# A change to a kernel

A Trainium2 kernel in raw Bass. Each change is traced through the code before it is run; then its result is given, and at the end why.

## The inputs

From the reference program:

~~~python
D_MODEL = 2048
BATCH = 1
SEQ = 512
DEPTH = 1
CHUNK = 64
HEAD_DIM = 128
SWA_Q_HEADS = 8
SWA_KV_HEADS = 2
SWA_GROUP = SWA_Q_HEADS // SWA_KV_HEADS
WINDOW = 128
WINDOW_CHUNKS = WINDOW // CHUNK
FOX_HEADS = 8
Q_BLOCK = 128
ROPE_THETA = 10000.0
D_FF = ((8 * D_MODEL // 3 + 255) // 256) * 256
EPS = 1e-6
NEG_INF = -1e30
SWA_Q_W = SWA_Q_HEADS * HEAD_DIM
SWA_KV_W = SWA_KV_HEADS * HEAD_DIM
FOX_W = FOX_HEADS * HEAD_DIM
IN_WIDTHS = (SWA_Q_W, SWA_KV_W, SWA_KV_W, FOX_W, FOX_W, FOX_W, FOX_HEADS, D_MODEL, D_MODEL)
IN_TOTAL = sum(IN_WIDTHS)
kernel_name = 'hybrid_swa_sink_fox_swiglu_adaln_block'
_drawn_inputs = setup_inputs
def setup_inputs(seed: int = 0) -> dict:
    key = jax.random.key(seed)
    ks = jax.random.split(key, 20)
    L, D = DEPTH, D_MODEL
    def nrm(k, shape, scale):
        return jax.random.normal(k, shape, jnp.float32) * scale
    return {
        'x': nrm(ks[0], (BATCH, SEQ, D), 1.0),
        'c': nrm(ks[1], (BATCH, D), 1.0),
        'w_ada': nrm(ks[2], (L, D, 6 * D), 0.5 * D ** -0.5),
        'b_ada': nrm(ks[3], (L, 6 * D), 0.01),
        'norm1_w': 1.0 + nrm(ks[4], (L, D), 0.02),
        'w_in': nrm(ks[5], (L, D, IN_TOTAL), D ** -0.5),
        'b_forget': 1.0 + nrm(ks[6], (L, FOX_HEADS), 0.5),
        'swa_q_norm_w': 1.0 + nrm(ks[7], (L, HEAD_DIM), 0.02),
        'swa_k_norm_w': 1.0 + nrm(ks[8], (L, HEAD_DIM), 0.02),
        'swa_sinks': nrm(ks[9], (L, SWA_Q_HEADS), 0.5),
        'fox_q_norm_w': 1.0 + nrm(ks[10], (L, HEAD_DIM), 0.02),
        'fox_k_norm_w': 1.0 + nrm(ks[11], (L, HEAD_DIM), 0.02),
        'w_o_swa': nrm(ks[12], (L, SWA_Q_W, D), SWA_Q_W ** -0.5),
        'w_o_fox': nrm(ks[13], (L, FOX_W, D), FOX_W ** -0.5),
        'w_out': nrm(ks[14], (L, D, D), D ** -0.5),
        'norm2_w': 1.0 + nrm(ks[15], (L, D), 0.02),
        'w_ffn_in': nrm(ks[16], (L, D, 2 * D_FF), D ** -0.5),
        'w_ffn_out': nrm(ks[17], (L, D_FF, D), D_FF ** -0.5),
    }
def setup_inputs(seed=0):
    import zlib
    import numpy as np
    out = dict(_drawn_inputs(seed))
    spreads = {}
    factors = {'b_ada': 5.848,
     'norm1_w': 8.0,
     'swa_q_norm_w': 8.0,
     'swa_k_norm_w': 8.0,
     'swa_sinks': 8.0,
     'fox_q_norm_w': 8.0,
     'fox_k_norm_w': 8.0,
     'norm2_w': 8.0}
    for name, (base, spread) in spreads.items():
        noise = np.random.default_rng([zlib.crc32(name.encode()), seed]).standard_normal(out[name].shape)
        drawn = base * np.exp(spread * noise) if base else spread * noise
        out[name] = __import__('jax').numpy.asarray(drawn.astype(out[name].dtype))
    for name, factor in factors.items():
        out[name] = (out[name] * factor).astype(out[name].dtype)
    return out
~~~

## The kernel

This version passes the check below. Parts that the changes do not touch are left out, as marked.

~~~python
from contextlib import ExitStack
import numpy as np
import concourse.bass as bass
from concourse import mybir
P = 128
ALU = mybir.AluOpType
ACT = mybir.ActivationFunctionType
F32 = mybir.dt.float32
F32R = mybir.dt.float32r
D = 2048
S = 512
TB = S // P
KD = D // P
DH = 128
# ... lines 15 to 31 left out
UK = 4
UN = 2 * P
RING = 4
LEAD = 3
GK = 2
G_N = KD // GK
RG = (4, 4, 4, 2, 2)
RG0 = (0, 4, 8, 12, 14)
R_SLOTS = 3
# ... lines 41 to 45 left out
C_R, C_N, C_I = B_R + B_N * (B_I - 1) + B_LAST, 4, D // UN
D_R, D_N, D_I = C_R + C_N * C_I, 8, D // UN // 2
E_R = D_R + D_N * D_I
STEP = KD // UK
# ... lines 50 to 54 left out
C_U = B_U + B_N * (B_I - 1) + B_LAST
D_U = C_U + 2 * C_N * C_I
HB = 2 * P
BLOCKS = 7
# ... lines 59 to 65 stand in the diff
    table = []
    for s in range(PAIRS):
        for g in range(PG):
            table.append((0, g, s, PAIRS))
    for g in range(PG, FG):
        for s in range(PAIRS):
            table.append((1, g, s, PAIRS))
# ... lines 73 to 80 stand in the diff
LAST_C = len(CHUNKS) - 1
Q_BASE = [sum(7 * g[3] for g in GROUPS[:i]) for i in range(NG)]
S_BASE = [sum(g[3] for g in GROUPS[:i]) for i in range(NG)]
STEPS = [(i, idx, d) for i in range(NG) for idx in range(7) for d in range(GROUPS[i][3])]
RING2 = 3
def step_no(i, idx, d):
    return Q_BASE[i] + idx * GROUPS[i][3] + d
def done_no(i, idx):
    return step_no(i, idx, GROUPS[i][3] - 1) + 1
ROWS0 = P + 3 * S + 2 * P
CONST_W = ROWS0 + 2 * S + HQ
def shape_constants():
    half = DH // 2
# ... lines 94 to 108 left out
def build_block(nc, x, c, w_ada, b_ada, norm1_w, w_in, b_forget, swa_q_norm_w, swa_k_norm_w,
                swa_sinks, fox_q_norm_w, fox_k_norm_w, w_o_swa, w_o_fox, w_out, norm2_w,
                w_ffn_in, w_ffn_out, consts, out):
    with ExitStack() as ctx:
        def sem(name):
            return ctx.enter_context(nc.semaphore(name))
        T = 4 * S
        arena_base = (nc.sbuf_base + 31) // 32 * 32
        arena_bytes = nc.sbuf_usable_end - arena_base
        def at(name, offset, cols, dt=F32):
            assert offset + 4 * cols <= arena_bytes, (name, offset, cols)
            return nc.alloc_sbuf_tensor_at(name, [P, cols], dt, offset=arena_base + offset)
        H = 0
        STORE = H + 2 * KD * T
        RAW = STORE + 36 * T
        WHI = RAW + RING * 4 * UK * UN
        WLO = WHI + RING * 4 * UK * UN
        SMALL = WLO + RING * 4 * UK * UN
        ONES = SMALL + 2400
        FORGET = ONES + 4 * P
# ... lines 129 to 157 left out
        mov = at("mov", H, PAIRS * 2 * CW, F32R)
        blocks_of = [at("blocks0", STORE + 24 * T, 8 * HB), at("blocks1", STORE + 28 * T, 8 * HB)]
        ht = at("ht", STORE + 32 * T, 2 * S)
        q12 = [at("q12_0", STORE + 34 * T, 2 * HB, F32R), at("q12_1", FORGET + 9 * T, 2 * HB, F32R)]
        u_stage = at("u_stage", STORE + 28 * T, 2 * CW, F32R)
        w_sum = [at("w_sum0", WHI + 14 * T, 4 * HB), at("w_sum1", FORGET + 7 * T, 4 * HB)]
# ... lines 164 to 179 stand in the diff
        small_all = at("small_all", SMALL, (ONES - SMALL) // 4)
        small, o = {}, 0
        for name, cols in (("ident", P), ("ones", P), ("mod", 6 * KD), ("bada", 6 * KD), ("vec", 52),
# ... lines 183 to 189 left out
        ident, ones, mod, bada, vec = (small[n] for n in ("ident", "ones", "mod", "bada", "vec"))
# ... lines 191 to 230 left out
        bank = [ctx.enter_context(nc.psum_tensor(f"bank{b}", [P, S], F32)) for b in range(8)]
        x_fm = nc.dram_tensor("x_fm", [KD, P, S], F32).ap()
        gate_fm = nc.dram_tensor("gate_fm", [2 * KD, P, S], F32).ap()
        y_fm = nc.dram_tensor("y_fm", [KD, P, S], F32).ap()
        u_fm = nc.dram_tensor("u_fm", [FG, BLOCKS, P, S], F32).ap()
        y_tm = nc.dram_tensor("y_tm", [TB, P, D], F32).ap()
        g2_row = nc.dram_tensor("g2_row", [1, D], F32).ap()
        raw_landed = [sem(f"raw_landed{s}") for s in range(RING)]
# ... lines 239 to 242 left out
        x_landed = [sem(f"x_landed{t}") for t in range(TB)]
        ones_set, vecs_turned, vecs_copied, cact_done = (
            sem("ones_set"), sem("vecs_turned"), sem("vecs_copied"), sem("cact_done"))
        chunk_landed = [sem(f"chunk_landed{j}") for j in range(R_SLOTS)]
        weights_ready = sem("weights_ready")
        g_landed = [sem("g_landed0"), sem("g_landed1")]
        x_squared, r_root, r_ready, diag_ready = (
            sem("x_squared"), sem("r_root"), sem("r_ready"), sem("diag_ready"))
        x_turned, xt_copied, xt_dve, x_spilled, xn_ready, xn_copied = (
            sem("x_turned"), sem("xt_copied"), sem("xt_dve"), sem("x_spilled"), sem("xn_ready"), sem("xn_copied"))
# ... lines 253 to 273 left out
        xr_landed = [sem("xr_landed0"), sem("xr_landed1")]
# ... lines 275 to 277 left out
        e_raw = [sem(f"e_raw{n}") for n in range(RING)]
        sums_done, hi_p, hi_s, lo_p, lo_s = sem("sums_done"), sem("hi_p"), sem("hi_s"), sem("lo_p"), sem("lo_s")
        e_unit, prod_done = sem("e_unit"), sem("prod_done")
        h2_blocks, h2_comb, h2_hi, q_ready = sem("h2_blocks"), sem("h2_comb"), sem("h2_hi"), sem("q_ready")
        ev_act, ev_dve = sem("ev_act"), sem("ev_dve")
        t_ready, h2_hi_t = sem("t_ready"), sem("h2_hi_t")
        sg_done, u_mul, u_comb, u_hi_done, u_ready, u_stored = (
# ... lines 285 to 291 stand in the diff
        w_oa_k = w_o_swa[0].rearrange("(t p) n -> p t n", p=P)
        w_of_k = w_o_fox[0].rearrange("(t p) n -> p t n", p=P)
# ... lines 294 to 297 left out
        out_tb = out[0].rearrange("(t p) n -> t p n", p=P)
        def tile(t, n, width=S):
            if isinstance(n, int):
                return t[:, n * width:(n + 1) * width]
            return t[:, bass.ds(n * width, width)]
# ... lines 303 to 310 left out
        after = {id(a): b for a, b in zip((ph_a, ph_b, ph_c), (ph_b, ph_c, ph_d))}
# ... lines 312 to 351 left out
        def chunk(c):
            w = RG[c // STEP] * P
            slot = c % R_SLOTS * RING * UK * UN
# ... lines 355 to 381 left out
        FIRST_SLOT = {1: 0, 2: 1, 4: 0, 5: 1, 6: 0, 7: 1}
        FIRST_AFTER = {3: 0, 4: 1, 5: 2, 6: 4, 7: 5}
# ... lines 384 to 405 stand in the diff
            if what == "t":
                return sums_done, n + d + 1
            if what == "r":
                return sums_done, n + steps + (d + 1 if d < steps - 1 else steps)
            if what == "q":
                return sums_done, n + 2 * steps + d + 1
            return sums_done, n + 3 * steps + d + 1
        def evicted(i, idx):
            first = sum(1 for g in GROUPS if g[0] == 0)
            if i < first and idx < 3:
                return ev_act, 2 * (FG - PG) + 2 * (3 * i + idx + 1)
# ... lines 417 to 431 stand in the diff
        swa_blocks = [list(range(max(qb - 1, 0), qb + 1)) for qb in range(TB)]
        def starts(blocks):
# ... lines 434 to 444 left out
        def _(sp):
            sp.dma_start(ident[:], consts[:, 0:P]).then_inc(const_landed, 16)
# ... lines 447 to 462 left out
            def load_first(p):
                k0 = p * GK
# ... lines 465 to 530 left out
            for v, (part, g, s, steps) in enumerate(UNITS):
                if v >= RING:
                    sp.wait_ge(lo_p, v - RING + 1)
                    if v - RING >= V0:
                        sp.wait_ge(sums_done, 3 * (v - RING - V0 + 1))
                dst = e_raw_slot(v).rearrange("p (k n) -> p k n", k=2)
                for half, c0 in enumerate((DFF + g * HB, g * HB)):
                    sp.dma_start(dst[:, :, half * HB:(half + 1) * HB],
                                 w_fi_k[:, 2 * s:2 * s + 2, c0:c0 + HB]).then_inc(e_raw[v % RING], 16)
            def load_w(i, d, k, n, dst, got):
# ... lines 541 to 591 stand in the diff
                if ks[0] == 0:
                    pe.wait_ge(lo_done, r + 1)
                whi, wlo = unit(w_hi, slot), unit(w_lo, slot)
                for k in ks:
                    if ready is not None:
                        pe.wait_ge(ready, reads(k0 + k))
                    for t, b in enumerate(banks):
# ... lines 599 to 603 left out
                        mm = nc.tensor.matmul(bank[b][:], lhsT=wlo[:, cols], rhs=xh, start=False, stop=last_k)
                if ks[-1] == UK - 1:
                    mm.then_inc(unit_done, 1)
            def cols_of_step(s):
                pe.wait_ge(ada_summed, s + 3)
                pe.wait_ge(col_copied, s + 1)
                for t in range(2):
                    mm = nc.tensor.matmul(bank[4][:, t:t + 1], lhsT=ada_sum[:, t * P:(t + 1) * P],
# ... lines 612 to 839 left out
            def plain_unit(v, g, s):
# ... lines 841 to 843 left out
                for k in range(2):
                    for part in range(2):
                        for t in range(2):
# ... lines 847 to 858 left out
                            else:
# ... lines 860 to 864 left out
                                mm = nc.tensor.matmul(b[:], lhsT=wl, rhs=later[0], start=False, stop=last,
# ... lines 866 to 869 left out
            for v, (part, g, s, steps) in enumerate(UNITS):
# ... lines 871 to 880 left out
                for idx, (bk, wb, qb) in enumerate(products):
# ... lines 882 to 884 left out
                    for t in range(2):
# ... lines 886 to 892 left out
                        mm = nc.tensor.matmul(dst, lhsT=wl, rhs=xh, start=False, stop=last, skip_group_check=True)
                    if last and idx < BLOCKS - 1:
# ... lines 895 to 902 stand in the diff
                        pe.wait_ge(ev_act, 2 * e + 1 + idx)
# ... lines 904 to 943 stand in the diff
                    x = piece(2 * d + s, u_piece)
# ... lines 945 to 951 stand in the diff
                        mm = nc.tensor.matmul(dst, lhsT=xl, rhs=tile(wh, s), start=False, stop=last, skip_group_check=True)
                mm.then_inc(e_unit, 1)
        @block.scalar
        def _(act):
            def split(ph, i, j, last):
                at_ = ahead(ph, i, j, last)
                if at_ is None:
                    return
                r, slot, use = numbers(*at_)
                act.wait_ge(raw_landed[slot], use * 32 + 32)
                act.wait_ge(unit_done, r - RING + 1)
                ws = numbers(at_[0], 0, at_[2])[0] % RING
                view = [unit(t, s) for t, s in ((w_raw, slot), (w_hi, ws))]
                nc.scalar.activation(view[1], view[0], ACT.Copy).then_inc(hi_done, 1)
# ... lines 966 to 1260 left out
            def evict(g):
# ... lines 1262 to 1265 left out
                nc.scalar.activation(blk(b0, 0, 2), bank[4][:], ACT.Copy).then_inc(ev_act, 1)
# ... lines 1267 to 1270 left out
            def u_high(g):
                act.wait_ge(u_comb, 3 * g + 3)
                if g == 0:
                    act.wait_ge(t_ready, PAIRS)
                else:
                    act.wait_ge(u_stored, 16 * g)
                nc.scalar.activation(u_stage[:].rearrange("p (b h n) -> p b h n", b=BLOCKS, h=2)[:, :, 0, :],
                                     blk(b0, 1, 7).rearrange("p (b n) -> p b n", b=BLOCKS), ACT.Copy).then_inc(u_hi_done, 1)
            def high_2(q):
# ... lines 1280 to 1287 stand in the diff
                    act.wait_ge(e_unit, NV + q - RING2 + 1)
                elif q == 1:
                    act.wait_ge(lo_s, NV - V0)
                else:
                    act.wait_ge(e_unit, NV - 2 if q == 0 else NV - 1)
                nc.scalar.activation(hi_ring[q % RING2][:], source[:], ACT.Copy).then_inc(hi_p, 1)
# ... lines 1294 to 1316 stand in the diff
            for s in range(PAIRS):
                high_p(2 * s + 2)
                if s + 1 < PAIRS:
# ... lines 1320 to 1348 left out
            for q, (i, idx, d) in enumerate(STEPS):
                if q >= RING2:
                    high_2(q)
                if q == RING2:
                    silu(FG - 1)
                if q == RING2 + 3:
# ... lines 1355 to 1362 stand in the diff
            def split(ph, i, j, last):
                at_ = ahead(ph, i, j, last)
                if at_ is None:
                    return
                r, slot, use = numbers(*at_)
# ... lines 1368 to 1370 left out
                v.tensor_tensor(lo, raw, hi.bitcast(F32), ALU.subtract).then_inc(lo_done, 1)
# ... lines 1372 to 1716 left out
            def evict(g, w):
# ... lines 1718 to 1731 left out
                v.tensor_tensor(c21, bank[3][:], c21, ALU.add).then_inc(ev_dve, 1)
                dve.wait_ge(e_unit, w + 1)
                dve.wait_ge(ev_dve, 7 * (g - PG) + 4)
                v.tensor_tensor(c12, bank[2][:], c12, ALU.subtract).then_inc(ev_dve, 1)
            def u_product(g):
                dve.wait_ge(ev_dve, 7 * (g - PG) + 6)
                for t in range(2):
                    dve.wait_ge(sg_done, 2 * g + t + 1)
                    dst = blk(b0, 2 - 2 * t, 2)
                    v.tensor_tensor(dst, blk(b0, 4 + 2 * t, 2), dst, ALU.mult).then_inc(u_mul, 1)
            def u_low(g):
                dve.wait_ge(u_hi_done, g + 1)
                stage = u_stage[:].rearrange("p (b h n) -> p b h n", b=BLOCKS, h=2)
                v.tensor_tensor(stage[:, :, 1, :], blk(b0, 1, 7).rearrange("p (b n) -> p b n", b=BLOCKS),
# ... lines 1746 to 1752 stand in the diff
            def form_t(i, d):
                dve.wait_ge(lo_p, NV + step_no(i, 0, d) + 1)
                dve.wait_ge(*y_landed_2(i, d))
# ... lines 1756 to 1801 stand in the diff
            low_p(1)
            h2_low(0)
            for s in range(PAIRS - 1):
# ... lines 1805 to 1831 left out
            for w in range(V0, NV):
# ... lines 1833 to 1860 left out
                g = ends(w - 4)
                if g is not None and 0 < g < FG:
                    u_low(g)
            for q, (i, idx, d) in enumerate(STEPS):
                last_d = GROUPS[i][3] - 1
                if q >= RING2:
                    low_2(q)
                if q == RING2:
                    u_product(FG - 1)
                    form_t(0, 0)
                    form_t(0, 1)
                if q == RING2 + 1:
                    dve.wait_ge(u_mul, 2 * FG)
                    comb_first(b0, u_comb, 3 * (FG - 1))
                if idx == 0 and d and q >= RING2:
                    form_t(i, d - 1)
# ... lines 1877 to 1885 left out
                if q == RING2 + 3:
                    u_low(FG - 1)
                if idx == 2:
# ... lines 1889 to 1900 stand in the diff
            g = nc.gpsimd
            pool.sem_inc(ada_summed, 2 + ADA0_STEPS)
# ... lines 1903 to 1912 left out
            def add_halves(s, accs, s_set):
                pool.wait_ge(ada_mac, s * (STEP * UK) + STEP * UK)
# ... lines 1915 to 1931 left out
            c0 = P + 2 * S
# ... lines 1933 to 1971 left out
            def residuals(i, last):
                for q in range(2):
                    pool.wait_ge(x2_done, 4 * i + 2 * q + 2)
                    pool.dma_start(xr[:, 2 * q * S:(2 * q + 2) * S].rearrange("p (k s) -> p k s", k=2),
                                   x_fm[bass.ds(4 * i + 2 * q, 2)].rearrange("k p s -> p k s")
                                   ).then_inc(xr_landed[q], 16)
                for q in range(2):
# ... lines 1979 to 1983 left out
                    pool.dma_start(y_fm[bass.ds(2 * d, 2)].rearrange("k p s -> p k s"),
                                   x2[:, bass.ds(2 * d * S, 2 * S)].rearrange("p (k s) -> p k s", k=2)
                                   ).then_inc(y_spilled, 16)
# ... lines 1987 to 2005 stand in the diff
                               u_stage[:].bitcast(F32).rearrange("p (b n) -> p b n", b=BLOCKS)).then_inc(u_stored, 16)
# ... lines 2007 to 2079 stand in the diff
def kernel(**inputs):
    import concourse.bacc as bacc
# ... lines 2082 to 2095 left out
~~~

## The check

Each version is built for the chip and then run in the instruction-level simulator with its race detector on. The run must end, and the outputs must be finite and agree with the reference within bounds. A version can fail by a data race, a semaphore race, a deadlock, NaN or inf, wrong values, a read of memory that it has not written, or a refusal by the build. The simulator fills memory that was never written with NaN and refuses most reads of bytes that still belong to an earlier tile. The race detector takes semaphore waits and drains, with what follows from them, as order. Queue order serves between TensorE's matmuls and transposes, except in the row-tile case below; on another engine it does not order a compute instruction's write after an earlier compute instruction's read, whatever the distance. It also counts as data races, when nothing orders them, two engines on one PSUM bank and 32-partition quadrant, reads included; two matmuls from different row tiles of one tiling mode into one bank and quadrant; and two Pool instructions in which different Q7 cores both read or both write the same 16 partitions, the cores being counted from each operand's start partition. A wait on an engine's compute instruction covers its earlier compute instructions. Most reads of SBUF or PSUM bytes last written under another tensor's name are refused, padding included.

## Change 1, to the kernel above

~~~diff
--- before.py
+++ after.py
@@ -59,7 +59,7 @@
 CW = BLOCKS * HB
 PAIRS = KD // 2
 FG = DFF // HB
-CHUNKS = (8, 8, 6)
+CHUNKS = (6, 8, 8)
 PG = 2
 V0 = PG * PAIRS
 def ffn_units():
@@ -73,8 +73,11 @@
     return table
 UNITS = ffn_units()
 NV = len(UNITS)
-assert sum(CHUNKS) == FG and CHUNKS[0] == PAIRS and all(n % 2 == 0 for n in CHUNKS)
-PRODUCTS = ((1, "b11", "a"), (3, "t", "c"), (5, "r", "a"), (2, "b21", "b"), (4, "q", "a"), (6, "b22", "c"), (0, "n", "a"))
+assert sum(CHUNKS) == FG and max(CHUNKS) == PAIRS and all(n % 2 == 0 for n in CHUNKS)
+PRODUCTS = ((1, "b11", "a"), (3, "t", "c"), (5, "r", "a"), (6, "b22", "c"), (4, "q", "a"), (2, "b21", "b"), (0, "n", "a"))
+Y11, Y22, Y12, Y21 = range(4)
+ADDED = {0: Y11, 1: Y22, 2: Y12, 3: Y12, 4: Y22, 5: Y11, 6: Y21}
+LAST_OF = {Y12: 3, Y22: 4, Y11: 5, Y21: 6}
 OG = D // (2 * S)
 GROUPS = [(c, n, sum(CHUNKS[:c]), CHUNKS[c] // 2) for c in range(len(CHUNKS)) for n in range(OG)]
 NG = len(GROUPS)
@@ -164,16 +167,14 @@
         w_slot = [at("w_slot0", WHI, 2 * CW, F32R), at("w_slot1", WHI + 7 * T, 2 * CW, F32R),
                   at("w_slot2", FORGET, 2 * CW, F32R)]
         xw = [at(f"xw{d}", RAW + 2 * d * T, 2 * S) for d in range(4)]
-        yw = [at(f"yw{d}", FORGET + (4 + 2 * d) * T if d < 3 else WHI, 2 * S) for d in range(4)]
-        zw = [at(f"zw{d}", (WHI + 2 * T, WHI + 4 * T, STORE + 24 * T, STORE + 26 * T)[d], 2 * S) for d in range(4)]
-        ww = [at(f"ww{d}", STORE + (32 + 2 * d) * T, 2 * S) for d in range(2)]
+        yw = [at(f"yw{d}", FORGET + (4 + 2 * d) * T if d < 3 else STORE + 24 * T, 2 * S) for d in range(4)]
+        zw = [at(f"zw{d}", WHI + 2 * d * T if d < 3 else STORE + 26 * T, 2 * S) for d in range(4)]
         hi_ring = [at(f"hi_ring{d}", (WHI + 8 * T, WHI + 12 * T, FORGET)[d], 2 * S, F32R) for d in range(RING2)]
         lo_ring = [at(f"lo_ring{d}", (WHI + 10 * T, WHI + 14 * T, FORGET + 2 * T)[d], 2 * S, F32R) for d in range(RING2)]
         y_t = [at(f"y_t{d}", (WHI + 6 * T, STORE + 28 * T, STORE + 30 * T)[d], 2 * S) for d in range(3)]
-        g2b = at("g2b", H + 42 * T, D)
-        x2t = [at(f"x2t{d}", H + (46 + 2 * d) * T, 2 * S) for d in range(4)]
-        scaled = at("scaled", H + 54 * T, 2 * S)
-        x2f = [at("x2f0", RAW + 6 * T, 2 * S), at("x2f1", WHI, 2 * S)]
+        x2f = at("x2f", STORE + 32 * T, 2 * S)
+        g2b = [at(f"g2b{d}", STORE + (34 + d) * T, S) for d in range(2)]
+        scaled = yw[0]
         xr = at("xr", STORE + 24 * T, 4 * S)
         sq2 = at("sq2", STORE + 28 * T, 2 * S)
         sumsq = at("sumsq", STORE + 30 * T, S)
@@ -285,7 +286,7 @@
             sem("sg_done"), sem("u_mul"), sem("u_comb"), sem("u_hi_done"), sem("u_ready"), sem("u_stored"))
         mov_landed = [sem(f"mov_landed{n}") for n in range(PAIRS)]
         y_landed = [sem(f"y_landed{n}") for n in range(3)]
-        mov_rest, y_stored, g2_moved = sem("mov_rest"), [sem(f"y_stored{n}") for n in range(3)], sem("g2_moved")
+        y_stored, g2_out, g2_got = [sem(f"y_stored{n}") for n in range(3)], sem("g2_out"), sem("g2_got")
         gate_mul, gated, last_steps, out_stored = sem("gate_mul"), sem("gated"), sem("last_steps"), sem("out_stored")
         w_in_k = w_in[0].rearrange("(t p) n -> p t n", p=P)
         w_ada_k = w_ada[0].rearrange("(t p) n -> p t n", p=P)
@@ -384,22 +385,22 @@
         NORM_BANKS = (0, 1, 2, 3, 5, 6, 7)
         COLS_AMONG = {3: 1, 7: 2, 10: 3, 13: 4}
         FILL = (18, 4, 7, 0, 0)
-        TOKENS = (TB // 2, 0, TB // 2, 0)
-        Y_COLS = (0, 1, 1, 0)
+        TOKENS = {Y11: TB // 2, Y22: 0, Y12: TB // 2, Y21: 0}
+        Y_COLS = {Y11: 0, Y22: 1, Y12: 1, Y21: 0}
         PAIR_A, PAIR_B, PAIR_C = ((7, 0), (3, 2)), (5, 1), (6, 4)
         def pair(i, name):
             return {"a": PAIR_A[i % 2], "b": PAIR_B, "c": PAIR_C}[name]
         def piece(s, q):
             return mov[:, s * 2 * CW + q * 2 * HB:s * 2 * CW + (q + 1) * 2 * HB]
         def x_landed_2(i, d):
-            return e_raw[d], 32 * NV // RING + 16 * (i + 1)
+            before = sum(1 for g in GROUPS[:i] if g[3] > d)
+            return e_raw[d], 32 * NV // RING + 16 * (before + 1)
         def y_landed_2(i, d):
-            return raw_landed[d], 32 * ((D_U + 2 * D_N * D_I) // RING) + 16 * (i + 1)
-        def z_landed_2(i, d):
-            return x_landed[d], 16 * (i + 2)
-        def w_landed_2(i, d):
-            m = S_BASE[i] + d
-            return g_landed[m % 2], 32 * (G_N // 2) + 16 * (m // 2 + 1)
+            before = sum(1 for g in GROUPS[:i] if g[3] > d)
+            return raw_landed[d], 32 * ((D_U + 2 * D_N * D_I) // RING) + 16 * (before + 1)
+        def z_landed_2(i, d, half):
+            before = sum(1 for g in GROUPS[:i] if g[3] > d)
+            return x_landed[d], 16 * (2 * before + half + 2)
         def formed(i, what, d):
             n = 3 * (NV - V0) + 4 * S_BASE[i]
             steps = GROUPS[i][3]
@@ -417,15 +418,33 @@
             if i < first:
                 return ev_dve, 7 * (FG - PG) + 2 * (4 * i + idx - 2)
             return ev_dve, 7 * (FG - PG) + 2 * (4 * first + 7 * (i - first) + idx + 1)
-        def y_place(r, dram):
-            i, e = divmod(r, 4)
+        def y_place(i, e, dram):
             n0 = (GROUPS[i][1] * 2 + Y_COLS[e]) * S
             return dram[TOKENS[e]:TOKENS[e] + 2, :, n0:n0 + S].rearrange("t p n -> p t n")
-        def landed_no(r):
-            return 16 * (r // 3 - (3, 3, 2)[r % 3] + 1)
-        def gated_no(r):
-            m = r - 4 * (NG - OG)
-            return m + 1 if m < 4 * OG - 2 else {4 * OG - 1: 4 * OG - 1, 4 * OG - 2: 4 * OG}[m]
+        def y_slot(i, e):
+            if e in (Y12, Y21):
+                return 2, 2 * i + (e == Y21)
+            return (i + (e == Y22)) % 2, i
+        def y_at(i, e):
+            return y_t[y_slot(i, e)[0]]
+        def y_free(i, e):
+            slot, use = y_slot(i, e)
+            return y_stored[slot], 16 * use
+        def y_got(i, e):
+            slot, use = y_slot(i, e)
+            return y_landed[slot], 16 * (use - (2 * OG if slot == 2 else OG) + 1)
+        def gated_no(i, e):
+            return 4 * (i - NG + OG) + (Y12, Y22, Y11, Y21).index(e) + 1
+        def turns(i, idx, d):
+            if i == NG - 1 and (idx, d) == (6, GROUPS[i][3] - 1):
+                return [(i, Y21)]
+            if d:
+                return []
+            if i == NG - 1 and idx == 0:
+                return [(i - 1, Y21)]
+            return [(i, e) for e, at_ in ((Y12, 3), (Y22, 4), (Y11, 6)) if idx == at_]
+        def residual_got(i, e):
+            return chunk_landed[0], 32 * len(range(0, STEP * len(RG), R_SLOTS)) + 16 * gated_no(i, e)
         def two(t):
             return t[:].rearrange("p (t n) -> p t n", t=2)
         fox_blocks = [list(range(qb + 1)) for qb in range(TB)]
@@ -541,51 +560,47 @@
                 c, g, p0, steps = GROUPS[i]
                 t0, c0 = 2 * (p0 + 2 * d) + k, (2 * g + n) * S
                 sp.dma_start(two(dst), w_fo_k[:, t0:t0 + 3:2, c0:c0 + S]).then_inc(got, 16)
-            def load_b21(i, d):
-                m = S_BASE[i] + d
-                if m >= 2:
-                    before = (i, d - 2) if d >= 2 else (i - 1, GROUPS[i - 1][3] - 2 + d)
-                    sp.wait_ge(*formed(before[0], "n", before[1]))
-                elif m == 0:
-                    sp.wait_ge(u_stored, 16 * FG)
-                load_w(i, d, 1, 0, ww[m % 2], g_landed[m % 2])
-            for d in range(4):
+            def load_b21(i):
+                for d in range(GROUPS[i][3]):
+                    sp.wait_ge(lo_p, NV + step_no(i, 3, d) + 1)
+                    load_w(i, d, 1, 0, zw[d], x_landed[d])
+            for d in range(GROUPS[0][3]):
                 sp.wait_ge(lo_p, NV - RING + d + 1)
                 sp.wait_ge(sums_done, 3 * (NV - RING + d - V0 + 1))
                 load_w(0, d, 0, 0, xw[d], e_raw[d])
-            for d in range(4):
-                if d in (0, 3):
-                    sp.wait_ge(e_unit, NV - 1 if d == 0 else NV)
+            sp.wait_ge(e_unit, NV - 1)
+            for d in range(GROUPS[0][3]):
                 load_w(0, d, 0, 1, yw[d], raw_landed[d])
-            for d in range(4):
-                if d == 2:
+            sp.wait_ge(e_unit, NV)
+            for d in range(GROUPS[0][3]):
+                load_w(0, d, 1, 1, zw[d], x_landed[d])
+            load_b21(0)
+            for i in range(1, NG):
+                new = range(GROUPS[i - 1][3], GROUPS[i][3])
+                if new:
                     sp.wait_ge(u_ready, FG)
-                load_w(0, d, 1, 1, zw[d], x_landed[d])
-            load_b21(0, 0)
-            load_b21(0, 1)
-            for i in range(NG):
-                for d in range(2, GROUPS[i][3]):
-                    load_b21(i, d)
-                if i + 1 == NG:
-                    break
-                for d in range(GROUPS[i + 1][3]):
-                    sp.wait_ge(lo_p, NV + step_no(i, 4, d) + 1)
-                    load_w(i + 1, d, 0, 1, yw[d], raw_landed[d])
-                for d in range(GROUPS[i + 1][3]):
-                    sp.wait_ge(lo_p, NV + step_no(i, 5, d) + 1)
-                    load_w(i + 1, d, 1, 1, zw[d], x_landed[d])
-                for d in range(GROUPS[i + 1][3]):
-                    sp.wait_ge(lo_p, NV + step_no(i, 6, d) + 1)
-                    load_w(i + 1, d, 0, 0, xw[d], e_raw[d])
-                for d in range(2):
-                    load_b21(i + 1, d)
-            c0 = (GROUPS[NG - 1][1] * 2 + Y_COLS[3]) * S
+                    sp.wait_ge(lo_p, NV)
+                    sp.wait_ge(sums_done, 3 * (NV - V0))
+                for d in range(GROUPS[i][3]):
+                    if d not in new:
+                        sp.wait_ge(lo_p, NV + step_no(i - 1, 4, d) + 1)
+                    load_w(i, d, 0, 1, yw[d], raw_landed[d])
+                for d in range(GROUPS[i][3]):
+                    if d not in new:
+                        sp.wait_ge(*formed(i - 1, "n", d))
+                    load_w(i, d, 1, 1, zw[d], x_landed[d])
+                for d in range(GROUPS[i][3]):
+                    if d not in new:
+                        sp.wait_ge(lo_p, NV + step_no(i - 1, 6, d) + 1)
+                    load_w(i, d, 0, 0, xw[d], e_raw[d])
+                load_b21(i)
+            c0 = (GROUPS[NG - 1][1] * 2 + Y_COLS[Y21]) * S
             for t in range(2):
                 sp.wait_ge(last_steps, 3 + t)
-                sp.dma_start(out_tb[TOKENS[3] + t][:, c0:c0 + S], tile(y_t[(4 * NG - 1) % 3], t)).then_inc(out_stored, 16)
+                sp.dma_start(out_tb[TOKENS[Y21] + t][:, c0:c0 + S], tile(y_at(NG - 1, Y21), t)).then_inc(out_stored, 16)
             sp.wait_ge(out_stored, 16 * 2)
-            for d in range(3):
-                sp.wait_ge(y_stored[d], 16 * len(range(d, 4 * NG - 1, 3)))
+            for slot, uses in enumerate((NG, NG, 2 * NG - 1)):
+                sp.wait_ge(y_stored[slot], 16 * uses)
         @block.tensor
         def _(pe):
             def gemm(r, slot, hi, lo, k0, banks, first, last, ready=None, reads=None, ks=range(UK)):
@@ -895,8 +910,8 @@
                         mm.then_inc(prod_done, 1)
                 mm.then_inc(e_unit, 1)
             def banks_free(i, idx):
-                if idx in (2, 4, 5, 6):
-                    pe.wait_ge(*evicted(i, {2: 0, 4: 2, 5: 1, 6: 4}[idx]))
+                if idx in (2, 3, 4, 6):
+                    pe.wait_ge(*evicted(i, {2: 0, 3: 1, 4: 2, 6: 4}[idx]))
                 elif i == 0:
                     e = FG - 1 - PG
                     if idx < 2:
@@ -904,40 +919,47 @@
                     if idx:
                         pe.wait_ge(ev_dve, 7 * e + (3 if idx == 1 else 2))
                 elif idx:
-                    pe.wait_ge(*evicted(i - 1, {1: 5, 3: 3}[idx]))
+                    pe.wait_ge(*evicted(i - 1, {1: 3, 5: 5}[idx]))
+                    if idx == 5 and GROUPS[i][0] == LAST_C:
+                        pe.wait_ge(gated, gated_no(i, Y12))
                 elif i == 1:
                     pe.wait_ge(ev_dve, 7 * (FG - PG))
                 else:
                     pe.wait_ge(*evicted(i - 2, 6))
                     if i == NG - 1:
-                        pe.wait_ge(xt_copied, 2 * TB + 4)
+                        pe.wait_ge(gated, gated_no(i - 1, Y11))
+            def spare(i, e):
+                return PAIR_B if e in (Y12, Y21) else PAIR_A[(i + 1) % 2]
             def turn_residual(i, e):
-                m = 4 * (i - NG + OG) + e
-                spare = PAIR_A[(i + 1) % 2]
-                if e == 0:
+                if e == Y12:
+                    pe.wait_ge(*evicted(i - 1, 5))
+                    if i > NG - OG:
+                        pe.wait_ge(gated, gated_no(i - 1, Y21))
+                elif e == Y22:
                     pe.wait_ge(*evicted(i - 1, 6))
+                elif e == Y11:
+                    pe.wait_ge(gated, gated_no(i, Y22))
                 else:
-                    pe.wait_ge(xt_copied, 2 * TB + m)
-                pe.wait_ge(xr_landed[m % 2], 16 * (D_I + m // 2 + 1))
+                    pe.wait_ge(*evicted(i, 5))
+                pe.wait_ge(*residual_got(i, e))
                 for t in range(2):
                     for k in range(4):
-                        mm = nc.tensor.transpose(bank[spare[t]][:, k * P:(k + 1) * P],
-                                                 x2f[m % 2][:, k * HB + t * P:k * HB + (t + 1) * P], ident[:])
+                        mm = nc.tensor.transpose(bank[spare(i, e)[t]][:, k * P:(k + 1) * P],
+                                                 x2f[:, k * HB + t * P:k * HB + (t + 1) * P], ident[:])
                 mm.then_inc(x_turned, 1)
             for q, (i, idx, d) in enumerate(STEPS):
                 c, n, p0, steps = GROUPS[i]
                 u_piece, _, name = PRODUCTS[idx]
+                if c == LAST_C:
+                    for j, e in turns(i, idx, d):
+                        turn_residual(j, e)
                 if d == 0:
                     banks_free(i, idx)
-                    if c > 0 and n == 0:
-                        pe.wait_ge(mov_landed[idx], 16 * (c + 1))
-                    if c == LAST_C and 2 <= idx < 6:
-                        turn_residual(i, idx - 2)
+                    if c > 0 and n == 0 or i == 0 and idx >= 3:
+                        pe.wait_ge(mov_landed[idx], 16 * (c + (1 if idx < 3 else 2)))
                 if i == 0 and idx == 0:
                     pe.wait_ge(mov_landed[2 * d], 16)
                     pe.wait_ge(mov_landed[2 * d + 1], 16)
-                if i == 0 and idx == 1 and d == steps - 1:
-                    pe.wait_ge(mov_rest, 32)
                 pe.wait_ge(lo_p, NV + q + 1)
                 wh, wl = hi_ring[q % RING2], lo_ring[q % RING2]
                 for s in range(2):
@@ -945,7 +967,7 @@
                     for t in range(2):
                         xh, xl = x[:, t * P:(t + 1) * P], x[:, HB + t * P:HB + (t + 1) * P]
                         dst = bank[pair(i, name)[t]][:]
-                        first = d == 0 and s == 0 and idx in (0, 1, 3)
+                        first = d == 0 and s == 0 and idx in (0, 1, 5)
                         last = d == steps - 1 and s == 1
                         nc.tensor.matmul(dst, lhsT=xh, rhs=tile(wh, s), start=first, stop=False, skip_group_check=True)
                         nc.tensor.matmul(dst, lhsT=xh, rhs=tile(wl, s), start=False, stop=False, skip_group_check=True)
@@ -1280,8 +1302,8 @@
                 i, idx, d = STEPS[q]
                 m = S_BASE[i] + d
                 source, ready = {"b11": (xw[d], x_landed_2(i, d)), "t": (xw[d], formed(i, "t", d)),
-                                 "r": (xw[d], formed(i, "r", d)), "b21": (ww[m % 2], w_landed_2(i, d)),
-                                 "q": (yw[d], formed(i, "q", d)), "b22": (zw[d], z_landed_2(i, d)),
+                                 "r": (xw[d], formed(i, "r", d)), "b21": (zw[d], z_landed_2(i, d, 1)),
+                                 "q": (yw[d], formed(i, "q", d)), "b22": (zw[d], z_landed_2(i, d, 0)),
                                  "n": (xw[d], formed(i, "n", d))}[PRODUCTS[idx][1]]
                 act.wait_ge(*ready)
                 if q >= RING2:
@@ -1294,23 +1316,24 @@
             def begin_y(i, idx):
                 if GROUPS[i][0] or idx >= 3:
                     return
-                r = 4 * i + (0, 1, 2)[idx]
                 act.wait_ge(e_unit, NV + done_no(i, idx))
-                if r >= 3:
-                    act.wait_ge(y_stored[r % 3], 16 * (r // 3))
-                elif r:
+                if i:
+                    act.wait_ge(*y_free(i, ADDED[idx]))
+                elif idx:
                     act.wait_ge(u_stored, 16 * FG)
                 for t in range(2):
-                    nc.scalar.activation(tile(y_t[r % 3], t), bank[pair(i, PRODUCTS[idx][2])[t]][:], ACT.Copy
+                    nc.scalar.activation(tile(y_at(i, ADDED[idx]), t), bank[pair(i, PRODUCTS[idx][2])[t]][:], ACT.Copy
                                          ).then_inc(ev_act, 1)
-            def copy_residual(i, e):
-                m = 4 * (i - NG + OG) + e
-                act.wait_ge(x_turned, 4 * TB + m + 1)
-                if m >= 4:
-                    act.wait_ge(gated, m - 3)
-                for t in range(2):
-                    op = nc.scalar.activation(tile(x2t[m % 4], t), bank[PAIR_A[(i + 1) % 2][t]][:], ACT.Copy)
-                op.then_inc(xt_copied, 1)
+            def load_residual(i, e):
+                n = gated_no(i, e)
+                if n == 1:
+                    act.wait_ge(u_stored, 16 * FG)
+                else:
+                    act.wait_ge(x_turned, 4 * TB + n - 1)
+                k0 = (GROUPS[i][1] * 2 + Y_COLS[e]) * 4
+                act.dma_start(x2f[:].rearrange("p (k n) -> p k n", k=4),
+                              y_fm[k0:k0 + 4, :, TOKENS[e] * P:TOKENS[e] * P + HB].rearrange("k p n -> p k n")
+                              ).then_inc(residual_got(i, e)[0], 16)
             high_p(1)
             h2_block(0)
             h2_high(0)
@@ -1355,8 +1378,13 @@
                     u_high(FG - 1)
                 if d == 2 and (idx or i):
                     begin_y(*((i, idx - 1) if idx else (i - 1, 6)))
-                if GROUPS[i][0] == LAST_C and d == 0 and idx >= 3:
-                    copy_residual(i, idx - 3)
+                if i == NG - OG and idx == 0 and d == 0:
+                    load_residual(i, Y12)
+                if GROUPS[i][0] == LAST_C and d == GROUPS[i][3] - 1:
+                    for j, e in turns(i, idx, 0):
+                        n = gated_no(j, e)
+                        if n < 4 * OG:
+                            load_residual(NG - OG + n // 4, (Y12, Y22, Y11, Y21)[n % 4])
         @block.vector
         def _(dve):
             v = nc.vector
@@ -1746,7 +1774,7 @@
                                 stage[:, :, 0, :].bitcast(F32), ALU.subtract).then_inc(u_ready, 1)
             def low_2(q):
                 i, idx, d = STEPS[q]
-                source = {"b21": ww[(S_BASE[i] + d) % 2], "q": yw[d], "b22": zw[d]}.get(PRODUCTS[idx][1], xw[d])
+                source = {"b21": zw[d], "q": yw[d], "b22": zw[d]}.get(PRODUCTS[idx][1], xw[d])
                 dve.wait_ge(hi_p, NV + q + 1)
                 v.tensor_tensor(lo_ring[q % RING2][:], source[:], hi_ring[q % RING2][:].bitcast(F32), ALU.subtract
                                 ).then_inc(lo_p, 1)
@@ -1756,46 +1784,58 @@
                 v.tensor_tensor(xw[d][:], yw[d][:], xw[d][:], ALU.subtract).then_inc(sums_done, 1)
             def form_r(i, d):
                 dve.wait_ge(lo_p, NV + step_no(i, 1, d) + 1)
-                dve.wait_ge(*z_landed_2(i, d))
+                dve.wait_ge(*z_landed_2(i, d, 0))
                 v.tensor_tensor(xw[d][:], zw[d][:], xw[d][:], ALU.add).then_inc(sums_done, 1)
             def form_q(i, d):
                 dve.wait_ge(*formed(i, "t", d))
                 v.tensor_tensor(yw[d][:], zw[d][:], yw[d][:], ALU.add).then_inc(sums_done, 1)
             def form_n(i, d):
-                dve.wait_ge(lo_p, NV + step_no(i, 3, d) + 1)
-                v.tensor_tensor(xw[d][:], ww[(S_BASE[i] + d) % 2][:], xw[d][:], ALU.subtract).then_inc(sums_done, 1)
+                dve.wait_ge(lo_p, NV + step_no(i, 5, d) + 1)
+                v.tensor_tensor(xw[d][:], zw[d][:], xw[d][:], ALU.subtract).then_inc(sums_done, 1)
             def add_y(i, idx):
-                e = {0: 0, 1: 1, 2: 2, 3: 0, 4: 1, 5: 2, 6: 3}[idx]
-                r, c = 4 * i + e, GROUPS[i][0]
+                e, c = ADDED[idx], GROUPS[i][0]
                 if c == 0 and idx < 3:
                     return
                 dve.wait_ge(e_unit, NV + done_no(i, idx))
-                if c == 0 and idx < 6:
-                    dve.wait_ge(*evicted(i, e))
-                elif c == 0:
-                    if r >= 3:
-                        dve.wait_ge(y_stored[r % 3], 16 * (r // 3))
-                elif idx in (0, 1, 2, 6):
-                    dve.wait_ge(y_landed[r % 3], landed_no(r))
+                if idx in (3, 4, 5):
+                    dve.wait_ge(*evicted(i, {3: 2, 4: 1, 5: 0}[idx]))
+                elif c:
+                    dve.wait_ge(*y_got(i, e))
                 else:
-                    dve.wait_ge(*evicted(i, e))
+                    dve.wait_ge(*y_free(i, e))
                 for t in range(2):
-                    y, src = tile(y_t[r % 3], t), bank[pair(i, PRODUCTS[idx][2])[t]][:]
+                    y, src = tile(y_at(i, e), t), bank[pair(i, PRODUCTS[idx][2])[t]][:]
                     if c == 0 and idx == 6:
                         v.tensor_copy(y, src).then_inc(ev_dve, 1)
                     else:
                         v.tensor_tensor(y, src, y, ALU.add).then_inc(ev_dve, 1)
+            def gate_2(i, e):
+                if (i, e) == (NG - 1, Y21):
+                    dve.wait_ge(*y_got(i, e))
+                else:
+                    dve.wait_ge(*evicted(i, LAST_OF[e]))
+                dve.wait_ge(g2_got, 16 * (2 * (i - NG + OG) + Y_COLS[e] + 1))
+                v.tensor_tensor(two(y_at(i, e)), two(y_at(i, e)), g2b[Y_COLS[e]][:, None, :].to_broadcast([P, 2, S]),
+                                ALU.mult).then_inc(gate_mul, 1)
+            def add_residual(i, e):
+                dve.wait_ge(gate_mul, gated_no(i, e))
+                dve.wait_ge(x_turned, 4 * TB + gated_no(i, e))
+                for t in range(2):
+                    b = (PAIR_B if e in (Y12, Y21) else PAIR_A[(i + 1) % 2])[t]
+                    op = v.tensor_tensor(tile(y_at(i, e), t), bank[b][:], tile(y_at(i, e), t), ALU.add)
+                op.then_inc(gated, 1)
             def add_last():
                 i = NG - 1
-                g2 = g2b[:, (GROUPS[i][1] * 2 + Y_COLS[3]) * S:(GROUPS[i][1] * 2 + Y_COLS[3] + 1) * S]
+                add_residual(i, Y11)
+                gate_2(i, Y21)
+                add_residual(i, Y21)
                 dve.wait_ge(e_unit, NV + done_no(i, 6))
-                dve.wait_ge(g2_moved, 32)
                 for t in range(2):
-                    v.tensor_tensor(tile(scaled, t), bank[pair(i, "a")[t]][:], g2, ALU.mult).then_inc(last_steps, 1)
-                dve.wait_ge(gated, gated_no(4 * NG - 1))
+                    v.tensor_tensor(tile(scaled, t), bank[pair(i, "a")[t]][:], g2b[0][:], ALU.mult).then_inc(last_steps, 1)
+                dve.wait_ge(gated, gated_no(i, Y21))
                 for t in range(2):
                     dve.wait_ge(last_steps, t + 1)
-                    y = tile(y_t[(4 * NG - 1) % 3], t)
+                    y = tile(y_at(i, Y21), t)
                     v.tensor_tensor(y, tile(scaled, t), y, ALU.add).then_inc(last_steps, 1)
             h2_scale(0, 0)
             h2_scale(0, 1)
@@ -1889,12 +1929,18 @@
                     if d == 0:
                         form_r(i, last_d)
                     form_q(i, d)
-                if idx == 3 and d:
+                if idx == 5 and d:
                     form_n(i, d - 1)
-                if idx == 4 and d == 0:
+                if idx == 6 and d == 0:
                     form_n(i, last_d)
-                if d == 2 and (idx or i):
-                    add_y(*((i, idx - 1) if idx else (i - 1, 6)))
+                j, before = (i, idx - 1) if idx else (i - 1, 6)
+                if d == 2 and j >= 0:
+                    add_y(j, before)
+                if j >= 0 and GROUPS[j][0] == LAST_C and before >= 3 and d == last_d:
+                    gate_2(j, ADDED[before])
+                j, before = (i, idx - 2) if idx >= 2 else (i - 1, idx + 5)
+                if j >= 0 and GROUPS[j][0] == LAST_C and before >= 3 and d == 0:
+                    add_residual(j, ADDED[before])
             add_last()
         @block.gpsimd
         def _(pool):
@@ -1987,19 +2033,16 @@
             each(pool, D_I, residuals)
             pool.wait_ge(mod_ready, 3 * KD + 1)
             pool.dma_start(g2_row.rearrange("a (k p) -> p (a k)", p=P), mod[:, 5 * KD:6 * KD],
-                           allow_slow_non_contiguous=True).then_inc(g2_moved, 16)
+                           allow_slow_non_contiguous=True).then_inc(g2_out, 16)
             def load_first_mov(s):
                 pool.wait_ge(e_unit, NV - PAIRS + s + 1)
                 dst = mov[:, s * 2 * CW:(s + 1) * 2 * CW].bitcast(F32).rearrange("p (b n) -> p b n", b=BLOCKS)
                 src = u_fm[s].rearrange("b p n -> p b n")
-                if s < PAIRS - 1:
-                    pool.dma_start(dst, src).then_inc(mov_landed[s], 16)
-                else:
-                    b = PRODUCTS[0][0]
-                    pool.dma_start(dst[:, b:b + 1], src[:, b:b + 1]).then_inc(mov_landed[s], 16)
-                    for k in range(b):
-                        pool.dma_start(dst[:, k:k + 1], src[:, k:k + 1]).then_inc(mov_rest, 16)
-                    pool.dma_start(dst[:, b + 1:BLOCKS], src[:, b + 1:BLOCKS]).then_inc(mov_rest, 16)
+                pool.dma_start(dst[:, 1:6:2], src[:, 1:6:2]).then_inc(mov_landed[s], 16)
+            def load_mov(c, idx):
+                size, p0, b = CHUNKS[c], sum(CHUNKS[:c]), PRODUCTS[idx][0]
+                dst = mov[:, 0:size * 2 * CW].bitcast(F32).rearrange("p (s b n) -> p s b n", s=size, b=BLOCKS)[:, :, b, :]
+                pool.dma_start(dst, u_fm[p0:p0 + size, b].rearrange("s p n -> p s n")).then_inc(mov_landed[idx], 16)
             def store_u(k):
                 pool.wait_ge(u_ready, k + 1)
                 pool.dma_start(u_fm[k].rearrange("b p n -> p b n"),
@@ -2007,73 +2050,45 @@
             for k in range(FG - 2):
                 store_u(k)
             pool.wait_ge(u_stored, 16 * CHUNKS[0])
-            for s in range(PAIRS):
+            for s in range(CHUNKS[0]):
                 load_first_mov(s)
                 if s == 3:
                     store_u(FG - 2)
+            pool.wait_ge(e_unit, NV + done_no(0, 0))
+            load_mov(0, 3)
+            load_mov(0, 4)
             store_u(FG - 1)
-            def load_y(r):
-                if r >= 4 * NG:
+            load_mov(0, 5)
+            load_mov(0, 6)
+            def load_y(i, e):
+                if i >= NG:
                     return
-                pool.wait_ge(y_stored[r % 3], 16 * (r // 3))
-                if GROUPS[r // 4][0]:
-                    pool.dma_start(two(y_t[r % 3]), y_place(r, y_tm)).then_inc(y_landed[r % 3], 16)
-            def load_mov(c, idx):
-                size, p0, b = CHUNKS[c], sum(CHUNKS[:c]), PRODUCTS[idx][0]
-                pool.wait_ge(e_unit, NV + done_no(OG * c - 1, idx))
-                dst = mov[:, 0:size * 2 * CW].bitcast(F32).rearrange("p (s b n) -> p s b n", s=size, b=BLOCKS)[:, :, b, :]
-                pool.dma_start(dst, u_fm[p0:p0 + size, b].rearrange("s p n -> p s n")).then_inc(mov_landed[idx], 16)
-            def load_residual(m):
-                if m >= 4 * OG:
-                    return
-                r = 4 * (NG - OG) + m
-                i, e = divmod(r, 4)
-                if m >= 2:
-                    pool.wait_ge(x_turned, 4 * TB + m - 1)
-                k0 = (GROUPS[i][1] * 2 + Y_COLS[e]) * 4
-                pool.dma_start(x2f[m % 2][:].rearrange("p (k n) -> p k n", k=4),
-                               y_fm[k0:k0 + 4, :, TOKENS[e] * P:TOKENS[e] * P + HB].rearrange("k p n -> p k n")
-                               ).then_inc(xr_landed[m % 2], 16)
-            def scale_add(r):
-                i, e = divmod(r, 4)
-                m, last = r - 4 * (NG - OG), r == 4 * NG - 1
-                n0 = (GROUPS[i][1] * 2 + Y_COLS[e]) * S
-                if last:
-                    pool.wait_ge(y_landed[r % 3], landed_no(r))
-                else:
-                    pool.wait_ge(*evicted(i, 3 + e))
-                pool.wait_ge(g2_moved, 32)
-                y = two(y_t[r % 3])
-                nc.gpsimd.tensor_tensor(y, y, g2b[:, n0:n0 + S][:, None, :].to_broadcast([P, 2, S]), ALU.mult
-                                        ).then_inc(gate_mul, 1)
-                pool.wait_ge(xt_copied, 2 * TB + m + 1)
-                pool.wait_ge(gate_mul, gated_no(r))
-                nc.gpsimd.tensor_tensor(y, y, two(x2t[m % 4]), ALU.add).then_inc(gated, 1)
+                pool.wait_ge(*y_free(i, e))
+                if GROUPS[i][0]:
+                    pool.dma_start(two(y_at(i, e)), y_place(i, e, y_tm)).then_inc(y_got(i, e)[0], 16)
+            def load_g2(i, half):
+                n0 = (GROUPS[i][1] * 2 + half) * S
+                pool.dma_start(g2b[half][:], g2_row[:, n0:n0 + S].to_broadcast([P, S])).then_inc(g2_got, 16)
+            pool.wait_ge(g2_out, 16)
+            for half in range(2):
+                load_g2(NG - OG, half)
             for i, (c, n, p0, steps) in enumerate(GROUPS):
-                if c == LAST_C and n == 0:
-                    pool.wait_ge(g2_moved, 16)
-                    pool.wait_ge(lo_p, NV + step_no(i - 1, 6, 3) + 1)
-                    pool.dma_start(g2b[:], g2_row.to_broadcast([P, D])).then_inc(g2_moved, 16)
-                    load_residual(0)
-                    load_residual(1)
                 for idx in range(7):
                     if n == OG - 1 and c < LAST_C:
+                        pool.wait_ge(e_unit, NV + done_no(i, idx))
                         load_mov(c + 1, idx)
-                    if c == LAST_C and 2 <= idx <= 5:
-                        load_residual(4 * (i - NG + OG) + idx)
-                    r = 4 * i + idx - 3
-                    if idx < 3 or r == 4 * NG - 1:
+                    e = ADDED[idx]
+                    if idx < 3 or (i, e) == (NG - 1, Y21):
                         continue
                     if c < LAST_C:
                         pool.wait_ge(*evicted(i, idx))
-                        pool.dma_start(y_place(r, y_tm), two(y_t[r % 3])).then_inc(y_stored[r % 3], 16)
+                        pool.dma_start(y_place(i, e, y_tm), two(y_at(i, e))).then_inc(y_free(i, e)[0], 16)
                     else:
-                        if r == 4 * NG - 2:
-                            scale_add(4 * NG - 1)
-                        scale_add(r)
-                        pool.wait_ge(gated, gated_no(r))
-                        pool.dma_start(y_place(r, out_tb), two(y_t[r % 3])).then_inc(y_stored[r % 3], 16)
-                    load_y(r + 3)
+                        pool.wait_ge(gated, gated_no(i, e))
+                        pool.dma_start(y_place(i, e, out_tb), two(y_at(i, e))).then_inc(y_free(i, e)[0], 16)
+                    load_y(*{Y12: (i, Y21), Y22: (i + 1, Y11), Y11: (i + 1, Y22), Y21: (i + 1, Y12)}[e])
+                    if c == LAST_C and n + 1 < OG and e in (Y22, Y21):
+                        load_g2(i + 1, Y_COLS[e])
 _INS = ["x", "c", "w_ada", "b_ada", "norm1_w", "w_in", "b_forget", "swa_q_norm_w", "swa_k_norm_w",
         "swa_sinks", "fox_q_norm_w", "fox_k_norm_w", "w_o_swa", "w_o_fox", "w_out", "norm2_w",
         "w_ffn_in", "w_ffn_out"]
~~~

### Trace

1. The diff in order.
 - `CHUNKS` (8,8,6)→(6,8,8). `PRODUCTS` swaps b21 and b22. New tables `ADDED`, `LAST_OF`.
 - SBUF: `ww` and `x2t` go; `yw[3]`, `zw`, `x2f`, `g2b` and `scaled` move.
 - Semaphores: `g2_moved` and `mov_rest` go; `g2_out` and `g2_got` come.
 - Helpers: landing counts, `y_slot`, `gated_no`, `turns`, `residual_got`.
 - SP: weight loads are reordered and b21 goes into `zw`.
 - PE: `banks_free`, `turn_residual` and the `mov_landed` waits change.
 - ScalarE: `high_2` sources and `begin_y` change; `load_residual` is new there.
 - VectorE: `low_2`, `form_*` and `add_y` change; `gate_2` and `add_residual` are new.
 - Pool: `load_first_mov`, `load_mov`, `load_y` and `load_g2` change.

2. Constants. T = 2048 B, DFF = 5632, FG = 22, PAIRS = 8, NV = 16 + 160 = 176, V0 = 16, OG = 2. GROUPS is (0,0,0,3), (0,1,0,3), (1,0,6,4), (1,1,6,4), (2,0,14,4), (2,1,14,4), so NG = 6. The first two groups now have 3 steps per product, where they had 4. In `STEPS`, q = 0,1,2 is (0,0,d) and q = 3 is (0,1,0). Before the change q = 3 was (0,0,3).

3. Space. `mov` takes 8·2·1792·4 = 114688 B = 56T, so H..STORE+24T. `yw[3]` is at 24T, `zw[3]` 26T, `y_t1` 28T, `y_t2` 30T, `x2f` 32..34T, `g2b` 34T and 35T, all relative to STORE. The last ends at 36T = RAW, so the layout adds no space.

4. Landing counts for weights. `before` counts earlier groups with more than d steps. For d = 3, group 2 is first and has `before` = 0; for d = 0 it is 2. SP issues exactly one b11 and one b12 per (i,d), and b22 then b21 on `x_landed[d]`, giving 16·(2·before+half+2) = 32, 48 for the first group. These agree.

5. Does anything still assume 4 steps in group 0? The VectorE loop, in printed lines that the diff leaves alone, reads `if q >= RING2: low_2(q)` and after it `if q == RING2: u_product(FG - 1); form_t(0, 0); form_t(0, 1)`.
 - At q = 3, `low_2(3)` does `dve.wait_ge(hi_p, NV + q + 1)`, hi_p ≥ 180.
 - ScalarE's `high_2(3)` supplies that increment. Its step is (0,1,0), `PRODUCTS[1]` is `"t"`, so the source is `(xw[0], formed(0, "t", 0))` and `act.wait_ge(*ready)` comes before the activation.
 - `formed(0,"t",0)` = sums_done ≥ 3·160 + 0 + 0 + 1 = 481.

6. Who raises sums_done to 481? The first 480 come from the units (3 each for 160 units); the 481st is `form_t(0, 0)`. That call stands after `low_2(3)` on the VectorE stream. VectorE waits for hi_p 180, ScalarE for sums_done 481, and 481 is behind VectorE's own wait.
 Could `form_t(0,0)` have been issued earlier, in lines left out? The printed lines place it at q == RING2 and its increment is numbered first among the group's four kinds, so a second issue would upset the count of the passing version. The other printed call, `if idx == 0 and d and q >= RING2`, needs q ≥ 3 with idx 0, which group 0 no longer has. Before the change q = 3 read b11 from SP's load, so no cycle existed.

7. Is hi_p perhaps incremented past 180 otherwise? `hi_p` gets one per unit and one per step from ScalarE, matched by `lo_p` in `pe.wait_ge(lo_p, NV + q + 1)`. After q = 0..2 it holds 179. The cycle closes.

8. PE `mov_landed` counts. `for s in range(CHUNKS[0]): load_first_mov(s)` now gives s = 0..5, so `mov_landed[0..5]` each get 16 and `mov_landed[6]` none. `load_mov(0, 3..6)` adds 16 to indices 3..6: indices 3,4,5 hold 32 and index 6 holds 16. PE at i = 0, idx 6 waits `16 * (c + (1 if idx < 3 else 2))` = 32. The next increment of index 6 is `load_mov(1, 6)`, issued after `e_unit, NV + done_no(1, 6)`, which is later than the waiting PE step. That is a second hang, independent of the first, and met later. For c = 0, idx 3: 16 + 16 = 32 is met.

9. `load_g2` against `u_stage`. `u_stage` covers STORE+28T..35T (3584·4 = 7T), and `g2b[0]` is STORE+34T..35T. Pool issues `store_u(FG - 1)`, two `load_mov` calls, `wait_ge(g2_out, 16)` and then `load_g2(NG - OG, 0)`, with no wait for u_stored = 16·22. The Trainium skill's "DMA: Bandwidth & Descriptors" says that two DMAs on one queue are not ordered and only the completion semaphore is. So a write of g2b[0] may meet the read of u_stage. It is a real race on paper. Is it reached? `store_u(21)` waits `u_ready, 22`, which needs `u_low(FG - 1)` at q == RING2 + 3 = 6 on VectorE. VectorE is stopped at q = 3, so Pool never issues it.

10. `x2f` at 32..34T is loaded after `act.wait_ge(u_stored, 16 * FG)`, which closes that overlap. SP's new `yw[3]`, `zw[3]` loads over `blocks0` wait for `u_ready, FG`, the last reader; closed.

11. Earlier changed accesses. `load_first_mov` copies blocks 1,3,5 after `e_unit, NV - PAIRS + s + 1`, as timed before, and into part of the same bytes. SP's `zw[0..2]` at WHI+0..6T follow `e_unit, NV`; `hi_ring[0]` starts at WHI+8T, so they are disjoint. `yw[0..2]` follow `NV - 1` as before. `load_mov(0,3)` writes block 6, which PE has not read yet. Nothing here fails before q = 3.

12. Weighing. The cycle of steps 5 to 7 is met first, at the fourth product step, on every schedule, because both waits are fixed by program order. The missing 16 on `mov_landed[6]` would hang a later step, and the `g2b[0]` race lies behind the first cycle. The forecast is a deadlock between VectorE's `low_2(3)` and ScalarE's `high_2(3)`.

Verdict before the run: it deadlocks (chance of passing: 3 in 100).

### Result

The version deadlocked.

~~~text
DeadlockException: Deadlock detected!
simulate(): machine quiescent with 41 timeline(s) still parked — deadlock:
  core 0 I-1459: parked on SemWait { wait: SyncWait { sync_type: semaphore, id: 211, ant_name: Some("lo_p"), wait_mode: sem_ge_imm, wait_value: Some(186), wait_reg: None }, receive_overhead_ns: 0 }
  core 0 I-15732: parked on SemWait { wait: SyncWait { sync_type: semaphore, id: 211, ant_name: Some("lo_p"), wait_mode: sem_ge_imm, wait_value: Some(180), wait_reg: None }, receive_overhead_ns: 29 }
~~~

## Trying a fix

Steps 5 to 7 found it: `lo_p` 180 is PE's wait at q = 3, and 186 is SP's in `load_b21(0)`; the excerpt shows only two of 41 waits. Both `form_t` calls must precede `low_2(3)`. Steps 8 and 9 and the `g2_got` order are mended too.

~~~diff
--- before.py
+++ after.py
@@ -957,5 +957,5 @@
                     banks_free(i, idx)
                     if c > 0 and n == 0 or i == 0 and idx >= 3:
-                        pe.wait_ge(mov_landed[idx], 16 * (c + (1 if idx < 3 else 2)))
+                        pe.wait_ge(mov_landed[idx], 16 * (c + (idx >= 3) + (idx < CHUNKS[0])))
                 if i == 0 and idx == 0:
                     pe.wait_ge(mov_landed[2 * d], 16)
@@ -1815,5 +1815,5 @@
                 else:
                     dve.wait_ge(*evicted(i, LAST_OF[e]))
-                dve.wait_ge(g2_got, 16 * (2 * (i - NG + OG) + Y_COLS[e] + 1))
+                dve.wait_ge(g2_got, 32 * (i - NG + OG + 1))
                 v.tensor_tensor(two(y_at(i, e)), two(y_at(i, e)), g2b[Y_COLS[e]][:, None, :].to_broadcast([P, 2, S]),
                                 ALU.mult).then_inc(gate_mul, 1)
@@ -1904,10 +1904,11 @@
             for q, (i, idx, d) in enumerate(STEPS):
                 last_d = GROUPS[i][3] - 1
+                if q == RING2:
+                    form_t(0, 0)
+                    form_t(0, 1)
                 if q >= RING2:
                     low_2(q)
                 if q == RING2:
                     u_product(FG - 1)
-                    form_t(0, 0)
-                    form_t(0, 1)
                 if q == RING2 + 1:
                     dve.wait_ge(u_mul, 2 * FG)
@@ -2071,4 +2072,5 @@
                 pool.dma_start(g2b[half][:], g2_row[:, n0:n0 + S].to_broadcast([P, S])).then_inc(g2_got, 16)
             pool.wait_ge(g2_out, 16)
+            pool.wait_ge(u_stored, 16 * FG)
             for half in range(2):
                 load_g2(NG - OG, half)
~~~

`form_t(0, 0)` needs only `lo_p` 177 and a landed `yw[0]`, so `high_2(3)` can run; `u_product` stays behind it because `silu` follows `high_2(3)`. `mov_landed[6]` now expects 16, 32, 48. `g2b` waits for the last store, and `gate_2` for both halves, since the second group loads half 1 first. Left-out lines likely form the third `t`; the unseen `chunk_landed` base and later accesses remain risks. Chance of passing: 72 in 100.

The patched version passed the check.

The run confirms the cure: `form_t(0, 0)` now precedes `low_2(3)`, and the version passes; it was not run on a chip. "Both `form_t` calls must precede" is false: `formed(0, "t", 1)` first feeds q = 4. With `form_t(0, 1)` early, `low_2(3)` also waits for `yw[1]`, which it does not need. The `mov_landed`, `u_stored` and `g2_got` hunks were not tested alone. `Y12`, gated first in each of the last two groups, already waited for `g2_got` 32 and 64, so that order needed no mending. The third `t` rests on left-out lines.

## Why change 1 failed

The rule comes from the code: each engine issues its stream in order, and a wait cannot be met by an increment behind it on the same stream, here by way of ScalarE. Four steps per product in group 0 protected these lines: q = 3 was then a b11 step fed by SP's load.

A chip would hang too (not run): the cycle lies in the program's own waits, and VectorE and ScalarE queues are strict FIFO.

The trace in hindsight. Steps 5 to 7 decided it: 180, 481 and 179 all recount. Step 8's second hang is real by count, though not run on its own; the patched version removes it.

Step 7 takes one `hi_p` per unit partly from left-out lines; the parked 180 fits that.

Step 9's doubt about `g2b[0]` over `u_stage` stays partly open. Within one queue of one DMA engine a later write comes after an earlier read, so "a real race on paper" claims more than is shown; across engines nothing is ordered. The patched version adds a `u_stored` wait there, and its pass does not show whether that wait was needed.

To carry over. When a change alters the length of a group of steps in a software pipeline, recompute which product each hard-coded step number (`q == RING2`) now meets, and check that its operand is formed before the first wait on the same engine that depends on it. Recount also the semaphores filled once per pass of a loop whose bound changed, such as `mov_landed` in `for s in range(CHUNKS[0])`, for the indices that the shorter loop no longer reaches.
